# A change to a kernel

A Trainium2 kernel in Tile. Each change is traced through the code before it is run; then its result is given, and at the end why.

## The inputs

From the reference program:

~~~python
D_MODEL = 1024
BATCH = 1
SEQ = 512
DEPTH = 2
N_NSA_HEADS = 8
N_NSA_KV = 2
NSA_GROUP = N_NSA_HEADS // N_NSA_KV
N_SB_HEADS = 4
N_FOX_HEADS = 4
HEAD_DIM = D_MODEL // (N_NSA_HEADS + N_SB_HEADS + N_FOX_HEADS)
MIX_WIDTH = (N_NSA_HEADS + N_SB_HEADS + N_FOX_HEADS) * HEAD_DIM
ROPE_DIM = HEAD_DIM // 4
ROPE_THETA = 500000.0
CMP_BLOCK = 32
CMP_STRIDE = 16
CMP_HIDDEN = HEAD_DIM
SEL_BLOCK = 64
SEL_TOPK = 16
WINDOW = 512
Q_BLOCK = 128
SEL_Q_BLOCK = 32
MEM_LEN = 256
N_MEM_HEADS = 4
MEM_HEAD_DIM = 64
D_FF = 2816
CONV_WIDTH = 3
EPS = 1e-6
NSA_Q = N_NSA_HEADS * HEAD_DIM
NSA_KV = N_NSA_KV * HEAD_DIM
NSA_GATES = 3 * N_NSA_HEADS
SB_W = N_SB_HEADS * HEAD_DIM
FOX_W = N_FOX_HEADS * HEAD_DIM
IN_COLS = NSA_Q + 6 * NSA_KV + NSA_GATES + 3 * SB_W + 3 * FOX_W + N_FOX_HEADS
kernel_name = "hybrid_nsa_stickbreak_fox_block"
_drawn_inputs = setup_inputs
def setup_inputs(seed: int = 0) -> dict:
    key = jax.random.key(seed)
    ks = jax.random.split(key, 24)
    f32 = jnp.float32
    def nrm(k, shape, fan_in):
        return jax.random.normal(k, shape, f32) * fan_in ** -0.5
    def gain(k, shape):
        return 1.0 + 0.02 * jax.random.normal(k, shape, f32)
    L, Dh = CMP_BLOCK, HEAD_DIM
    MW = N_MEM_HEADS * MEM_HEAD_DIM
    return {
        "x": jax.random.normal(ks[0], (BATCH, SEQ, D_MODEL), f32),
        "mem": jax.random.normal(ks[1], (BATCH, MEM_LEN, D_MODEL), f32),
        "norm_mix": gain(ks[2], (DEPTH, D_MODEL)),
        "w_in": nrm(ks[3], (DEPTH, D_MODEL, IN_COLS), D_MODEL),
        "b_forget": 3.0 + 0.1 * jax.random.normal(ks[4], (DEPTH, N_FOX_HEADS), f32),
        "cmp_pe_k": 0.1 * jax.random.normal(ks[5], (DEPTH, L, Dh), f32),
        "cmp_pe_v": 0.1 * jax.random.normal(ks[6], (DEPTH, L, Dh), f32),
        "cmp_wk1": nrm(ks[7], (DEPTH, L, Dh, CMP_HIDDEN), L * Dh),
        "cmp_wk2": nrm(ks[8], (DEPTH, CMP_HIDDEN, Dh), CMP_HIDDEN),
        "cmp_wv1": nrm(ks[9], (DEPTH, L, Dh, CMP_HIDDEN), L * Dh),
        "cmp_wv2": nrm(ks[10], (DEPTH, CMP_HIDDEN, Dh), CMP_HIDDEN),
        "w_out": nrm(ks[11], (DEPTH, MIX_WIDTH, D_MODEL), MIX_WIDTH),
        "norm_cross": gain(ks[12], (DEPTH, D_MODEL)),
        "norm_mem": gain(ks[13], (DEPTH, D_MODEL)),
        "w_mq": nrm(ks[14], (DEPTH, D_MODEL, MW), D_MODEL),
        "w_mk": nrm(ks[15], (DEPTH, D_MODEL, MW), D_MODEL),
        "w_mv": nrm(ks[16], (DEPTH, D_MODEL, MW), D_MODEL),
        "w_mo": nrm(ks[17], (DEPTH, MW, D_MODEL), MW),
        "norm_ffn": gain(ks[18], (DEPTH, D_MODEL)),
        "w_up": nrm(ks[19], (DEPTH, D_MODEL, 2 * D_FF), D_MODEL),
        "conv_w": nrm(ks[20], (DEPTH, CONV_WIDTH, 2 * D_FF), CONV_WIDTH),
        "conv_b": 0.01 * jax.random.normal(ks[21], (DEPTH, 2 * D_FF), f32),
        "w_down": nrm(ks[22], (DEPTH, D_FF, D_MODEL), D_FF),
        "norm_final": gain(ks[23], (D_MODEL,)),
    }
def setup_inputs(seed=0):
    import zlib
    import numpy as np
    out = dict(_drawn_inputs(seed))
    spreads = {}
    factors = {'norm_mix': 3.871,
     'b_forget': 3.921,
     'cmp_pe_k': 8.0,
     'norm_cross': 8.0,
     'norm_mem': 8.0,
     'norm_ffn': 2.867,
     'conv_b': 5.663,
     'norm_final': 2.915}
    for name, (base, spread) in spreads.items():
        noise = np.random.default_rng([zlib.crc32(name.encode()), seed]).standard_normal(out[name].shape)
        drawn = base * np.exp(spread * noise) if base else spread * noise
        out[name] = __import__('jax').numpy.asarray(drawn.astype(out[name].dtype))
    for name, factor in factors.items():
        out[name] = (out[name] * factor).astype(out[name].dtype)
    return out
~~~

## The kernel

This version passes the check below. Parts that the changes do not touch are left out, as marked.

~~~python
import heapq
import re
from contextlib import ExitStack
import numpy as np
import concourse.bass as bass
import concourse.tile as tile
from concourse import mybir
from concourse._compat import with_exitstack
FT = mybir.dt.float32
FR = mybir.dt.float32r
BF = mybir.dt.bfloat16
AF = mybir.ActivationFunctionType
OP = mybir.AluOpType
AX = mybir.AxisListType
TABLED = (AF.Exp, AF.Ln, AF.Silu)
S = 512
D = 1024
L = 2
NF = 22
NH = 11
NSLOT, NW, NRAW = 67, 8, 6
WRAW = 560
EPS = 1e-6
NEG = -1e30
T_Q, T_KC, T_VC, T_KS, T_KW, T_QS, T_KSB, T_QF, T_KF = 0, 4, 5, 6, 7, 8, 10, 12, 14
FIRST = [T_KC, T_VC, T_Q, T_Q + 1]
FPART, FNUM = 4, 2
KORD = [0, 1, 2, 3, 6, 7, 4, 5]
NA, NB = 4, 7
WCJ = 8 // (8 - NB)
NT = 1
VPOS = 2
SPREAD = 0.65
C_ID, C_MQ, C_MT, C_TRI, C_TRU, C_CA, C_CM, C_HM, C_RW, C_BLK, C_END = (
    0, 128, 256, 512, 640, 1152, 1280, 1408, 1412, 1418, 1420)
class Buf:
    def __init__(self, plan, kind, shape, dtype, name, real=None):
        self.plan, self.kind, self.shape, self.dtype, self.name, self.real = plan, kind, list(shape), dtype, name, real
        self.log, self.last, self.left, self.bank, self.held, self.dram = [], -1, 0, False, False, False
        dims, st = [], 1
        for n in reversed(self.shape[1:]):
            dims.insert(0, (n, st))
            st *= n
        self.full = View(self, 0, self.shape[0], 0, dims, (), 4)
    def __getitem__(self, i):
        return self.full[i]
    def rearrange(self, *a, **k):
        return self.full.rearrange(*a, **k)
    def bitcast(self, d):
        return self.full.bitcast(d)
class View:
    def __init__(self, buf, p0, p1, off, dims, path, size):
        self.buf, self.p0, self.p1, self.off, self.dims, self.path = buf, p0, p1, off, dims, path
    def _make(self, p0, p1, off, dims, step):
        return View(self.buf, p0, p1, off, dims, self.path + (step,), 4)
    def __getitem__(self, idx):
        idx = idx if isinstance(idx, tuple) else (idx,)
        p0, p1, off = self.p0, self.p1, self.off
        dims, src = [], [(p1 - p0, None)] + list(self.dims)
        k = 0
        for i in idx:
            if i is None:
                dims.append((1, 0))
                continue
            n, st = src[k]
            if isinstance(i, slice):
                a, b, step = i.indices(n)
                if k == 0:
# ... lines 69 to 75 left out
            k += 1
        return self._make(p0, p1, off, dims + src[max(k, 1):], ("i", idx))
    def rearrange(self, pat, **kw):
        lhs, rhs = [[t.split() if t[0] != "(" else t[1:-1].split() for t in re.findall(r"\([^)]*\)|\S+", s)]
                    for s in pat.split("->")]
        size, stride = {}, {}
        for g, (n, st) in zip(lhs[1:], self.dims):
            known = int(np.prod([kw[t] for t in g if t in kw]))
            for t in reversed(g):
                size[t], stride[t] = kw.get(t, n // known), st
                st *= size[t]
        dims = []
        for g in rhs[1:]:
            dims.append((int(np.prod([size[t] for t in g])), stride[g[-1]]))
        return self._make(self.p0, self.p1, self.off, dims, ("r", pat, kw))
    def bitcast(self, d):
        return self._make(self.p0, self.p1, self.off, self.dims, ("b", d))
    def to_broadcast(self, shape):
        dims = [(n, 0 if o == 1 and n > 1 else st) for n, (o, st) in zip(shape[1:], self.dims)]
        return self._make(self.p0, self.p1, self.off, dims, ("t", shape))
    def size(self):
        return int(np.prod([n for n, _ in self.dims])) if self.dims else 1
    def area(self):
        if self.buf.bank:
            return 0, 128, 0, 1 << 30
        return self.p0, self.p1, self.off, self.off + sum((n - 1) * st for n, st in self.dims) + 1
    def ap(self):
        a = self.buf.real
        for s in self.path:
            a = (a[s[1]] if s[0] == "i" else a.rearrange(s[1], **s[2]) if s[0] == "r"
                 else a.bitcast(s[1]) if s[0] == "b" else a.to_broadcast(s[1]))
        return a
class Op:
    __slots__ = ("i", "eng", "fn", "cost", "tail", "deps", "after", "wait", "ready", "new", "bufs", "prio", "end", "name", "alts")
class Plan:
    PEN = {"ACT": 0, "DVE": 245, "POOL": 0, "SP": 0}
    LAG = {("PE", "PE"): 0, ("PE", "ACT"): 200, ("PE", "DVE"): 200, ("ACT", "ACT"): 150, ("ACT", "DVE"): 150,
           ("ACT", "POOL"): 180, ("DVE", "ACT"): 200, ("DVE", "DVE"): 128, ("DVE", "POOL"): 180, ("POOL", "DVE"): 50,
           ("POOL", "PE"): 170, ("POOL", "ACT"): 150, ("POOL", "POOL"): 65}
    def __init__(self, tc, caps):
        self.nc, self.caps = tc.nc, caps
        self.ops = []
        nc = self.nc
        self.engines = {"PE": nc.tensor, "ACT": nc.scalar, "DVE": nc.vector, "POOL": nc.gpsimd, "SP": nc.sync}
        self.bias = 0
    def buf(self, kind, shape, dtype, name):
        b = Buf(self, kind, shape, dtype, name)
        b.bank = kind == "ps"
        return b
    def fixed(self, tile_, shape, dtype, name):
        return Buf(self, None, shape, dtype, name, tile_)
    def add(self, eng, name, outs, ins, fn, cost, tail=0, alts=()):
        op = Op()
        op.alts = {eng: (fn, cost)}
        op.alts.update(alts)
        op.i, op.eng, op.fn, op.cost, op.tail, op.name = len(self.ops), eng, fn, cost, tail, name
        op.prio = op.i + self.bias
        op.deps, op.after, op.new, op.bufs, op.end = {}, [], [], [], None
        for views, wr in ((ins, False), (outs, True)):
            for v in views:
                b = v.buf
                if b not in op.bufs:
                    op.bufs.append(b)
                    if b.last < 0 and b.kind is not None:
                        op.new.append(b)
                    b.last = op.i
                    b.left += 1
                p0, p1, lo, hi = v.area()
                keep = []
                for e in b.log:
                    q, w, a0, a1, l, h = e
                    hit = a0 < p1 and p0 < a1 and l < hi and lo < h
                    if hit and (wr or w) and q is not op:
                        op.deps[q.i] = q
                    if not (wr and p0 <= a0 and a1 <= p1 and lo <= l and h <= hi):
                        keep.append(e)
                keep.append((op, wr, p0, p1, lo, hi))
                b.log = keep
        self.ops.append(op)
        return op
    def after(self, op, first):
        op.deps[first.i] = first
    def run(self):
# ... lines 159 to 211 left out
        def better(e, op, t):
            if len(op.alts) == 1:
                return False
            end = max(t, op.ready[e]) + op.alts[e][1] + self.PEN[e]
            for x, (_, c) in op.alts.items():
                if x != e and max(clock[x], op.ready[x]) + c + self.PEN[x] < end:
                    c += sum(ops[i].alts[x][1] for p, i in avail[x] if p < op.prio and not done[i])
                    if max(clock[x], op.ready[x]) + c + self.PEN[x] < end:
                        return True
            return False
# ... lines 222 to 252 left out
        while len(order) < len(ops):
            best = None
            for e in self.engines:
                c = pick(e)
                if c is not None and (best is None or c[0] < best[0]):
                    best = c + (e,)
            assert best is not None, "no instruction can go on"
            start, op, e = best
            op.eng = e
            op.fn, op.cost = op.alts[e]
            made[op.i] = [b for b in op.bufs if b.kind is not None and not b.held]
            for b in made[op.i]:
# ... lines 265 to 269 left out
                live[k].append(b)
            clock[e] = start + op.cost
            op.end = start + op.cost
            if op.tail:
                dma = max(dma, op.end + 640) + op.tail
# ... lines 275 to 291 left out
        for op in order:
            for b in made[op.i]:
                n, pool = self.caps[b.kind]
                b.real = pool.tile(b.shape, b.dtype, name=b.name, tag=b.kind, bufs=n)
            op.fn()
class Engine:
    def __init__(self, plan, key):
        self.plan, self.key, self.only = plan, key, False
    def _cost(self, name, out, ins, kw):
        n = max([out.size()] + [v.size() for v in ins if isinstance(v, View) and v.size() > 1])
        sbuf = not any(v.buf.bank for v in [out] + ins)
        if self.key == "ACT":
            views = isinstance(kw.get("scale"), View) + isinstance(kw.get("bias"), View)
            return (94 if sbuf else 51) + 0.833 * n + 95 * views + 91 * ("accum_out" in kw)
        if self.key == "DVE":
            fast = sbuf and name in ("tensor_copy", "tensor_scalar", "memset")
            return 62 + (0.52 if fast else 1.042) * n + 67 * any(isinstance(v, View) and v.size() == 1 for v in ins)
        return {"memset": 104, "scalar_tensor_tensor": 95, "tensor_tensor": 150}.get(name, 120) + {
            "memset": 0.3, "scalar_tensor_tensor": 1.39, "tensor_tensor": 2.1}.get(name, 3.4) * n
    def __getattr__(self, name):
        def call(out, *args, **kw):
            full = lambda v: v.full if isinstance(v, Buf) else v
            out = full(out)
            args = [full(a) for a in args]
            kw = {k: full(v) for k, v in kw.items()}
            outs, ins = [out], [a for a in args if isinstance(a, View)]
            for k, v in kw.items():
                if isinstance(v, View):
                    (outs if k == "accum_out" else ins).append(v)
            real = lambda v: v.ap() if isinstance(v, View) else v
            eng = self.plan.engines[self.key]
            def fn():
                return getattr(eng, name)(real(out), *[real(a) for a in args], **{k: real(v) for k, v in kw.items()})
            if name == "activation" and args[1] in TABLED:
                ins = ins + [self.plan.table.full]
            if name == "dma_start":
                src = args[0]
                outs = [v for v in outs if isinstance(v, View)]
                size = ins[0] if ins else out
                nbytes = size.size() * (size.p1 - size.p0) * 4
                near = outs and ins and not any(v.buf.dram for v in outs + ins)
                cost = 1000 if self.key == "POOL" else 650 if near else 475
                if self.only:
                    return name, outs, ins, fn, cost, nbytes / 355.0
                return self.plan.add(self.key, name, outs, ins, fn, cost, nbytes / 355.0)
            if name == "matmul":
                n = args[1].size()
                c = max(64, n) / 2.4
                if args[1].buf.dtype == FT or (args[1].buf.dtype == FR and n < 256):
                    c *= 4
                if not kw.get("start"):
                    ins = ins + [out]
                return self.plan.add("PE", name, outs, ins, fn, max(c, 104) + 3)
            if name == "transpose":
                return self.plan.add("PE", name, outs, ins, fn, 110)
            cost = self._cost(name, out, ins, kw)
            if self.only:
                return name, outs, ins, fn, cost, 0
            return self.plan.add(self.key, name, outs, ins, fn, cost)
        return call
class Any:
    def __init__(self, engines):
        self.engines = engines
    def _add(self, forms):
        done = []
        for e, name, args, kw in forms:
            eng = self.engines[e]
            eng.only = True
            done.append((e,) + getattr(eng, name)(*args, **kw))
            eng.only = False
        e, name, outs, ins, fn, cost, tail = done[0]
        return eng.plan.add(e, name, outs, ins, fn, cost, tail, {d[0]: (d[4], d[5]) for d in done[1:]})
    def dma(self, o, a, on=("SP", "POOL")):
        return self._add([(e, "dma_start", (o, a), {}) for e in on])
    def copy(self, o, a, on):
        return self._add([(e, "activation", (o, a, AF.Copy), {}) if e == "ACT" else (e, "tensor_copy", (o, a), {})
                          for e in on])
    def scale(self, o, a, r, on):
        return self._add([(e, "activation", (o, a, AF.Copy), {"scale": r}) if e == "ACT" else
                          (e, "tensor_scalar", (o, a, r, None), {"op0": OP.mult}) for e in on])
    def tt(self, o, a, b, op, on):
        return self._add([(e, "tensor_tensor", (o, a, b), {"op": op}) for e in on])
    def square(self, o, a, on):
        return self._add([(e, "activation", (o, a, AF.Square), {}) if e == "ACT" else
                          (e, "tensor_tensor", (o, a, a), {"op": OP.mult}) for e in on])
@with_exitstack
def tile_hybrid_trunk(ctx: ExitStack, tc: tile.TileContext, xT, memT, win_t, win_n0, win_n1, win_n2,
                      wout_a, wout_b, wout_c, wmq, wmk, wmv, wmo, wup, wdn, cw1, cw2k, cw2v, cpe, gains, gfin,
                      convp, bfg, cst, rope, out):
    nc = tc.nc
    sb = ctx.enter_context(tc.tile_pool(name="sb", bufs=1))
    ps = ctx.enter_context(tc.tile_pool(name="ps", bufs=1, space=bass.MemoryType.PSUM))
    dram = ctx.enter_context(tc.tile_pool(name="dram", bufs=1, space=bass.MemoryType.DRAM))
    plan = Plan(tc, {"slot": (NSLOT, sb), "w": (NW, sb), "raw": (NRAW, sb), "kcx": (1, sb),
                           "s32": (24, sb), "s128": (8, sb), "ps": (8, ps)})
    ve, se, te, gp, sy = [Engine(plan, k) for k in ("DVE", "ACT", "PE", "POOL", "SP")]
    an = Any({"DVE": ve, "ACT": se, "POOL": gp, "SP": sy})
    uid = [0]
    def nm(s):
        uid[0] += 1
        return f"{s}{uid[0]}"
    def slot(dt=FT, shape=(128, 512), name="s"):
        return plan.buf("slot", shape, dt, nm(name))
    def small(shape, dt=FT, name="m"):
        return plan.buf("s32" if int(np.prod(shape[1:])) <= 32 else "s128", shape, dt, nm(name))
    def const(shape, dt=FT, name="c"):
        n = nm(name)
        return plan.fixed(sb.tile(list(shape), dt, name=n, tag=n, bufs=1), shape, dt, n)
    def psum(tag, shape=(128, 512)):
        return plan.buf("ps", shape, FT, nm(tag))
    table = plan.table = const([1, 1], name="table")
    def load_table(name):
        plan.add("ACT", "table", [table.full], [], lambda: nc.scalar.preload_act_table_set(name), 1300)
    def f(ap):
        return ap.bitcast(FT)
    def mm(o, a, b, start=False, stop=False, on=False):
        te.matmul(o, a, b, start=start, stop=stop, skip_group_check=on)
    def load_w(src, n, shape, parts=None):
        h, l = [plan.buf("w", (128, n), FR, nm("w")).full for _ in range(2)]
        a, b = shape
        c = parts or -(-n // WRAW)
        if a == 1:
            cuts = [(src[:, :, k * b // c:(k + 1) * b // c], k * b // c, (k + 1) * b // c) for k in range(c)]
        else:
            cuts = [(src[:, k * a // c:(k + 1) * a // c], k * a // c * b, (k + 1) * a // c * b) for k in range(c)]
        def piece(v, c0, c1):
            def fn():
                raw = plan.buf("raw", (128, c1 - c0), FT, nm("wr"))
                sy.dma_start(raw, v)
                split(h[:, c0:c1], l[:, c0:c1], raw)
            return fn
        w = h.rearrange("p (a b) -> p a b", a=a), l.rearrange("p (a b) -> p a b", a=a)
        todo = [piece(*k) for k in cuts]
        if parts:
            return w, todo
        for t in todo:
            t()
        return w
    class Prefetch:
        def __init__(self, specs, ahead):
            self.specs, self.ahead, self.got = specs, ahead, {}
            self.n = 0
        def get(self, i):
            while self.n < min(len(self.specs), i + 1 + self.ahead):
                self.got[self.n] = load_w(*self.specs[self.n])
                self.n += 1
            return self.got.pop(i)
    cs = const([128, C_END], name="cst")
    gn = const([128, L, 4, 8], name="gains")
    gf = const([128, 8], name="gfin")
    cvp = const([128, L, 2 * NF, 4], name="conv")
    bft = const([128, L, 4], name="bft")
    ident = cs[:, C_ID:C_ID + 128]
    truf = cs[:, C_TRU:C_TRU + 512]
    cadd = cs[:, C_CA:C_CA + 128].rearrange("p (a n) -> p a n", a=4)
    cmul = cs[:, C_CM:C_CM + 128].rearrange("p (a n) -> p a n", a=4)
    hm = cs[:, C_HM:C_HM + 4]
    rows = [cs[:, C_RW + n:C_RW + n + 1] for n in range(6)]
    blk = cs[:, C_BLK:C_BLK + 2]
    identb = const([128, 128], BF, "identb")
    maskq = const([128, 512], FT, "maskq")
    maskt = const([128, 384], BF, "maskt")
    tri = const([128, 128], FR, "tri")
    onef = const([128, 128], FT, "onef")
    ones = const([128, 128], FR, "ones")
    nones = const([128, 128], FR, "nones")
    epst = const([128, 1], FT, "eps")
    rots = [const([128, S], FT, "rot") for _ in range(2)]
    def constants():
        ve.memset(onef, 1.0)
        ve.tensor_copy(ones, onef)
        ve.memset(epst, EPS)
        sy.dma_start(bft, bfg)
        sy.dma_start(cs, cst)
        ve.tensor_copy(identb, ident)
        gp.memset(maskq[:, 0:384], 0.0)
        ve.tensor_copy(maskq[:, 384:512], cs[:, C_MQ:C_MQ + 128])
        ve.tensor_copy(maskt[:, 0:256], cs[:, C_MT:C_MT + 256])
# ... lines 470 to 472 left out
        for t in rots:
            gp.memset(t, 0.0)
        sy.dma_start(cvp, convp)
        sy.dma_start(gf, gfin)
    xkeep = [plan.fixed(dram.tile([128, S], FT, name=f"xk{j}"), [128, S], FT, "xk") for j in range(8)]
    for b in xkeep:
# ... lines 479 to 481 left out
    def load_x(j):
        xs[j] = slot(name="x")
        sy.dma_start(xs[j], xsrc[j])
    ALL = slice(0, S)
    HALVES = (slice(0, S // 2), slice(S // 2, S))
    class Norm:
        def __init__(self, g):
            self.g, self.hi, self.lo = g, [None] * 8, [None] * 8
            self.acc, self.begun, self.r = None, set(), None
        def tile(self, j, t=ALL, square=True):
            x = xs[j]
            if self.hi[j] is None:
                self.hi[j], self.lo[j] = slot(FR, name="hh"), slot(FR, name="hl")
            hi, lo = self.hi[j][:, t], self.lo[j][:, t]
            an.scale(hi, x[:, t], self.g[:, j:j + 1], ("ACT", "DVE"))
            ve.scalar_tensor_tensor(lo, x[:, t], self.g[:, j:j + 1], f(hi), op0=OP.mult, op1=OP.subtract)
            if square:
                self.square(j, t)
        def square(self, j, t=ALL):
            x = xs[j]
            if self.acc is None:
                self.acc = slot(name="sa")
            if t.stop not in self.begun:
                self.begun |= {t.stop, S // 2} if t == ALL else {t.stop}
                an.square(self.acc[:, t], x[:, t], ("ACT",))
                return
            sq = slot(name="sq")
            an.square(sq[:, t], x[:, t], ("ACT",))
            an.tt(self.acc[:, t], self.acc[:, t], sq[:, t], OP.add, ("DVE", "POOL"))
        def rstd(self, t=ALL):
            if self.acc is None:
                for j in range(8):
                    self.square(j)
            if self.r is None:
                self.r = slot(name="rstd")
            rstd_bcast([self.acc[:, t]], t.stop - t.start, self.r[:, t])
            return self.r
    class Final:
        def __init__(self):
            self.acc, self.sq, self.xg, self.parts = None, {}, {}, None
        def tile(self, j, t):
            x = xs[j]
# ... lines 524 to 530 left out
            else:
                an.tt(self.acc, self.acc, sq, OP.add, ("DVE", "POOL"))
            self.xg[j] = slot(name="xg")
            an.scale(self.xg[j], x, gf[:, j:j + 1], ("ACT", "DVE"))
        def finish(self, t):
            if not self.parts:
                h, l = slot(FR, name="ah"), slot(FR, name="al")
                ve.tensor_copy(h, self.acc)
                ve.tensor_tensor(l, self.acc, f(h), op=OP.subtract)
                self.parts, self.r = [h, l], slot(name="rstd")
            ss, r = psum("acc")[:, t], self.r[:, t]
            for p in self.parts:
                mm(ss, ones, p[:, t], start=p is self.parts[0])
            for j in range(8 - NT, 8):
                mm(ss, onef, self.sq[j, t.start], stop=j == 7)
            se.activation(r, ss, AF.Ln, bias=epst, scale=1.0 / D)
            se.activation(r, r, AF.Exp, scale=-0.5)
            plan.bias += 10000
            for j in range(0, 8, 2):
                y = slot(shape=(128, 2, 256), name="y")
                for c in range(2):
                    if j + c < 8 - NT:
                        an.tt(y[:, c], self.xg[j + c][:, t], r, OP.mult, ("DVE", "POOL"))
                    else:
                        ve.scalar_tensor_tensor(y[:, c], xs[j + c][:, t], gf[:, j + c:j + c + 1], r, op0=OP.mult, op1=OP.mult)
                an.dma(out[:, j:j + 2, t], y, ("SP", "ACT"))
            plan.bias -= 10000
    def rstd_bcast(parts, n, r=None):
        ss = psum("acc")
        k = 0
        for p in parts:
            h = slot(FR, name="ah")
            l = slot(FR, name="al")
            ve.tensor_copy(h[:, :n], p)
            ve.tensor_tensor(l[:, :n], p, f(h[:, :n]), op=OP.subtract)
            for t in (h, l):
                mm(ss[:, :n], ones, t[:, :n], start=k == 0, stop=k == 2 * len(parts) - 1)
                k += 1
        if r is None:
            r = slot(name="rstd")[:, :n]
        se.activation(r, ss[:, :n], AF.Ln, bias=epst, scale=1.0 / D)
        se.activation(r, r, AF.Exp, scale=-0.5)
        return r
    def rstd_nat(parts, nt):
        ss = psum("acc")
        for t in range(nt):
            for i, p in enumerate(parts):
                mm(ss[:, t:t + 1], p[:, t * 128:(t + 1) * 128], onef[:, 0:1], start=i == 0, stop=i == len(parts) - 1)
        r = small([128, nt], name="rn")
        se.activation(r, ss[:, :nt], AF.Ln, bias=epst, scale=1.0 / D)
        se.activation(r, r, AF.Exp, scale=-0.5)
        return r
    def proj_k(o, w, h, k, n, start, stop):
        mm(o, w[0][:, k], h[0][k], start=start)
        mm(o, w[0][:, k], h[1][k])
        mm(o, w[1][:, k], h[0][k], stop=stop)
    def split(hi, lo, src, scale=None):
        v = src.full if isinstance(src, Buf) else src
        on = ("DVE",) if v.buf.bank else ("DVE", "POOL")
        if scale is None:
            an.copy(hi, src, ("ACT", "DVE"))
            an.tt(lo, src, f(hi), OP.subtract, on)
        else:
            se.activation(hi, src, AF.Copy, scale=scale)
            ve.scalar_tensor_tensor(lo, src, scale, f(hi), op0=OP.mult, op1=OP.subtract)
    def stack(src):
        a = slot(FR, name="sta")
        b = slot(FR, name="stb")
        split(a[0:64], a[64:128], src[0:64])
        split(b[64:128], b[0:64], src[64:128])
        return a, b
    def dup(src, scale=None, n=S):
        res = []
        for i in range(2):
# ... lines 605 to 617 left out
    mkeep = [[plan.fixed(dram.tile([128, 512], FT, name=f"mk{i}_{c}"), [128, 512], FT, "mk") for c in range(8)]
# ... lines 619 to 650 left out
    def mem_load(i):
        hh, hl = [], []
        for c in range(4):
            hi, lo = slot(FR, name="mh"), slot(FR, name="ml")
            sy.dma_start(f(hi), mkeep[i][2 * c])
            sy.dma_start(f(lo), mkeep[i][2 * c + 1])
            for a in range(2):
                hh.append(hi[:, a * 256:a * 256 + 256])
                hl.append(lo[:, a * 256:a * 256 + 256])
        return hh, hl
    def mem_k(i, hh, hl):
        kd = []
        for j in range(2):
            w = load_w(wmk[i, j], 1024, (8, 128))
            o = psum("pj")
            for k in range(8):
                proj_k(o[:, :256], w, (hh, hl), k, 256, k == 0, k == 7)
            kd += dup(o[:, :256], 0.125, 256)
        return kd
# ... lines 670 to 684 left out
    def nat_evac(o, v, r, nh):
        an.scale(v, o[:, :64 * nh], r, ("ACT", "DVE"))
    def softmax_rows(Sps, P, off, w, sums, nmx):
        se.activation(P[:, off:off + w], Sps, AF.Exp, bias=nmx, accum_out=sums)
    def inv_sum(sums, gate):
        r = small([128, 4], name="rs")
        ve.tensor_scalar(r, sums, 1e-30, None, op0=OP.max)
        ve.reciprocal(r, r)
        if gate is not None:
            ve.tensor_tensor(r, r, gate, op=OP.mult)
        return r
    def causal_pair(heads, acc_get, first, last, done):
        st = [{}, {}]
        def s0(u):
            q, q2, kd, _, gate = heads[u]
            Ps = [slot(name="P") for _ in range(3)]
            P = {3: Ps[0], 2: Ps[1][:, 0:384], 0: Ps[1][:, 384:512], 1: Ps[2][:, 0:256]}
# ... lines 702 to 722 left out
        def s1(u):
            P = st[u]["P"]
            st[u]["pt"] = []
            for blocks in ([(0, i) for i in range(4)], [(1, i) for i in (1, 2, 3)], [(3, 3), (2, 2), (2, 3)]):
                t = psum("T")
                n = len(blocks) * 128
                for b, (kt, i) in enumerate(blocks):
                    te.transpose(t[:, b * 128:b * 128 + 128], P[i][:, kt * 128:kt * 128 + 128], ident)
                p = slot(name="pt")
                an.copy(p[:, :n], t[:, :n], ("ACT", "DVE"))
                st[u]["pt"].append(p)
        def s2():
            acc = acc_get()
            for kt, (b, o) in enumerate(((0, 0), (1, 0), (2, 128), (2, 0))):
                c0 = kt * 128
                for u in range(2):
                    mm(acc[64 * u:64 * u + 64, c0:512], heads[u][3](kt), st[u]["pt"][b][:, o:o + 512 - c0],
                       start=first and kt == 0, stop=last and kt == 3, on=True)
            if done is not None:
                done(acc)
        return [[lambda: s0(0), lambda: s0(1)], [lambda: s1(0), lambda: s1(1)], [s2]]
    def cross_map(q, kd, vt, vi, tok, done):
        st = {}
        def s0():
            P = slot(name="cp")
# ... lines 748 to 764 left out
        def s1():
            P = st["P"]
            hi, lo = slot(FR, name="cph"), slot(FR, name="cpl")
            st["pt"] = hi, lo
            t = psum("T")
            for kt in range(2):
                for c in range(2):
                    te.transpose(t[:, kt * 256 + c * 128:kt * 256 + c * 128 + 128],
                                 P[:, c * 256 + kt * 128:c * 256 + kt * 128 + 128], ident)
            split(hi, lo, t)
        def s2():
            acc = psum("acc")
            hi, lo = st["pt"]
            for kt in range(2):
                for n_, t in enumerate((hi, lo)):
                    mm(acc[:, :256], vt[kt][:, vi], t[:, kt * 256:kt * 256 + 256], start=kt == 0 and n_ == 0, stop=kt == 1 and n_ == 1)
            done(acc[:, :256])
# ... lines 782 to 838 left out
        def s2():
            acc = psum("acc")
            for kt in range(4):
                g, o, c0, w = seg[kt]
                c1 = kt * 128
                for u in range(2):
                    mm(acc[64 * u:64 * u + 64, c1:], heads[u][2](kt), st[u]["pt"][g][:, o + c1 - c0:o + w],
                       start=kt == 0, stop=kt == 3, on=True)
            done(acc)
        return [[lambda: s0(0), lambda: s0(1)], [lambda: s1(0), lambda: s1(1)], [s2]]
    class OPair:
        def __init__(self, put, tok=ALL, dst=None):
            self.put, self.n, self.tok, self.dst = put, 0, tok, dst
        def done(self, half):
            def fn(acc):
                if self.dst is None:
                    self.dst = slot(FR, name="oh"), slot(FR, name="ol")
                if self.n == 0:
                    self.src = slot(name="os")
                o = self.src[:, self.tok]
                r, o_ = (slice(0, 64), slice(64, 128)) if half == 0 else (slice(64, 128), slice(0, 64))
                t = slot(name="ot")[:, self.tok]
                an.copy(t[r], acc[o_], ("ACT", "DVE"))
                ve.tensor_tensor(o[r], acc[r], t[r], op=OP.add)
                self.n += 1
                if self.n == 2:
                    split(*[x[:, self.tok] for x in self.dst], o)
                    self.put(*self.dst)
            return fn
    class Filler:
        def __init__(self):
            self.jobs, self.done = [], set()
        def add(self, name, gen, cost, ready=None):
            self.jobs.append([name, gen, cost, ready])
        def cost(self):
            return sum(j[2] for j in self.jobs)
        def step(self):
            job = next((j for j in self.jobs if j[3] is None or j[3]()), None)
            if job is None:
                return None
            try:
                c = next(job[1])
                job[2] -= c
                return c
            except StopIteration:
                self.jobs.remove(job)
                self.done.add(job[0])
                return 0
        def pump(self, ns):
            while ns > 0:
                c = self.step()
                if c is None:
                    return
                ns -= c
        def require(self, name):
            while name not in self.done and any(j[0] == name for j in self.jobs):
                self.step()
        def drain(self):
            while self.jobs:
                assert self.step() is not None
# ... lines 899 to 917 left out
    def layer(i, nrm):
        W = {}
        R = {}
        fill = Filler()
        def setup():
            if i == 0:
                constants()
            R["r"] = nrm.rstd()
            R["rn"] = rstd_nat([nrm.acc], 4)
            cr, sr = slot(name="cr"), slot(name="sr")
            for a, t in enumerate((cr, sr)):
                sy.dma_start(t, rope[:, a])
                ve.tensor_tensor(t, t, R["r"], op=OP.mult)
            R["cs"] = cr, sr
        h = (nrm.hi, nrm.lo)
        ropen = [0]
        def interleave(kx, a, b, op):
            for g in range(2):
                for par in range(2):
                    av, bv = [t[64 * g:64 * g + 64].rearrange("p (n h l) -> p l h n", l=2, h=8)[:, par] for t in (a, b)]
                    ve.tensor_tensor(kx[64 * par:64 * par + 64, :, 32 * g:32 * g + 32], av, bv, op=op)
# ... lines 939 to 952 left out
        def job_t(tl, evac):
            w = first.pop((i, tl), None) or load_w(win_t[i, tl], 1024, (8, 128))
            yield 0
            o = psum("pj")
            for k in range(8):
                proj_k(o, w, h, k, S, k == 0, k == 7)
                yield 650
            if "r" not in R:
                setup()
            evac(o)
        def plain(o, scale=1.0):
            t = slot(name="pl")
            ve.scalar_tensor_tensor(t, o, scale, R["r"], op0=OP.mult, op1=OP.mult)
            return t
        def job_n(name, src, width, nh, tail):
            ws = [load_w(src[i, :, 4 * c:4 * c + 4], 4 * width, (4, width)) for c in range(2)]
            yield 0
# ... lines 970 to 1025 left out
        def gate_tail(t, o):
            if t == 0:
                R["g"] = small([128, 4, 24], name="g")
                R["nrn"] = small([128, 4], name="nrn")
                ve.tensor_scalar(R["nrn"], R["rn"], -1.0, None, op0=OP.mult)
            if t < 4:
                se.activation(R["g"][:, t], o[:, 256:280], AF.Exp, scale=R["nrn"][:, t:t + 1])
                return
            g = R["g"]
            ve.tensor_scalar(g, g, 1.0, None, op0=OP.add)
            ve.reciprocal(g, g)
        def gate(hd, t):
            return lambda: R["g"][:, :, hd * 3 + t]
        def comp(which):
            def fn(o):
                kx = plan.buf("kcx", (128, 8, 66), FT, nm("kcx"))
                an.dma(kx[:, :, 64:66], cpe[i, which])
                w1 = []
                for c in range(2):
                    w = slot(FT, (128, 4, 128), name="cw1")
                    sy.dma_start(w, cw1[i, which, :, 4 * c:4 * c + 4])
                    w1.append(w)
                w2 = small([128, 128], name="w2")
                if which == 0:
                    sy.dma_start(w2[0:64], cw2k[i])
                    rope_evac(o, kx)
                else:
                    sy.dma_start(w2[0:64, 0:64], cw2v[i])
                    interleave(kx, o, R["r"], OP.mult)
                R["cx", which] = kx, w1, w2
# ... lines 1056 to 1125 left out
            def s1():
                t = psum("T")
                for i_ in range(4):
                    te.transpose(t[:, i_ * 128:i_ * 128 + 128], st["s"][:, i_].rearrange("p b n -> p (b n)"), ident)
                x = slot(name="pc")
                an.copy(x, t, ("ACT", "DVE"))
                R["pc", g] = x
            return [s0, s1]
        def acc_cmp(p, cell):
            def fn():
                g, a = divmod(p, 2)
                acc = psum("acc")
                r = slice(64 * a, 64 * a + 64)
                mm(acc, R["vc"][g][r].rearrange("p a d -> p (a d)"), R["pc", g][r], start=True, on=True)
                cell.append(acc)
                return acc
            return fn
        OT = {}
        def ev_sbq(p):
            def fn(o):
                W["sq", 2 * p], W["sq", 2 * p + 1] = dup(plain(o, 0.125))
            return fn
        def ev_sbk(p):
            def fn(o):
                W["sk", 2 * p], W["sk", 2 * p + 1] = stack(plain(o))
            return fn
        def ev_fq(p):
            def fn(o):
                qs = stack(plain(o))
                for a, q in enumerate(qs):
                    r, o_ = (slice(0, 64), slice(64, 128)) if a == 0 else (slice(64, 128), slice(0, 64))
                    q2 = slot(FR, name="q2")
                    an.copy(q2[r], f(q[r]), ("ACT", "DVE"))
                    an.copy(q2[o_], f(fst["T"][0][o_]), ("ACT", "DVE"))
                    W["fq", 2 * p + a] = q, q2
            return fn
        def ev_fk(p):
            def fn(o):
                t = plain(o, 0.125)
                for a in range(2):
                    r, o_ = (slice(0, 64), slice(64, 128)) if a == 0 else (slice(64, 128), slice(0, 64))
                    hi, lo = slot(FR, name="dh"), slot(FR, name="dl")
                    split(hi[r], lo[r], t[r])
                    an.dma(f(hi[o_]), f(hi[r]))
                    hd = 2 * p + a
                    an.scale(lo[o_], f(fst["T"][1][o_]), hm[o_, hd:hd + 1], ("ACT", "DVE"))
                    W["fk", hd] = hi, lo
            return fn
        def ev_q(p):
            def fn(o):
                W["q", 2 * p], W["q", 2 * p + 1] = stack(rope_evac(o))
            return fn
        def ev_k(name):
            def fn(o):
                W[name] = dup(rope_evac(o, scale=0.125))
            return fn
        TC, NC_ = 5200, 10900
# ... lines 1183 to 1205 left out
        def late(make, reqs):
            cell = []
            def stage(d, n):
                def fn():
                    if not cell:
                        cell.append(make())
                    cell[0][d][n]()
                return fn
            items.append(([[stage(0, 0), stage(0, 1)], [stage(1, 0), stage(1, 1)], [stage(2, 0)]], reqs))
        def out(k):
            def fn(acc):
                OT[k] = slot(FR, name="oh"), slot(FR, name="ol")
                split(*OT[k], acc)
            return fn
        def value(name, c):
            return lambda kt: W[name][kt][:, 64 * c:64 * c + 64]
# ... lines 1222 to 1238 left out
        nrm2 = Norm(gn[:, i, 1])
        def job_wo(src, k0, k1):
            for j in range(8):
                w = load_w(src[i, j], (k1 - k0) * 128, (k1 - k0, 128))
                if k0 == 0:
                    load_x(j)
# ... lines 1245 to 1253 left out
        def have(k0, k1):
            return lambda: all(KORD[k] in OT for k in range(k0, k1))
# ... lines 1256 to 1259 left out
        def add_product(w, wide, o_, nrm, split_):
            for t in split_:
                for j in range(8):
                    o = psum(("pj", "S")[j % 2])[:, :t.stop - t.start]
                    b, c = divmod(j, wide)
                    s_ = slice(c * 128, c * 128 + 128)
                    for k, (hi, lo) in enumerate(o_):
                        mm(o, w[b][0][:, k, s_], hi[:, t], start=k == 0)
                        mm(o, w[b][0][:, k, s_], lo[:, t])
                        mm(o, w[b][1][:, k, s_], hi[:, t], stop=k == len(o_) - 1)
                    ve.tensor_tensor(xs[j][:, t], xs[j][:, t], o, op=OP.add)
                    nrm.tile(j, t)
# ... lines 1272 to 1278 left out
        for t in HALVES:
# ... lines 1280 to 1282 left out
                    oj = o[:, 256 * j:256 * j + 256]
                    mm(oj, ws[j][0][:, k], nrm2.hi[k][:, t], start=k == 0)
                    mm(oj, ws[j][0][:, k], nrm2.lo[k][:, t])
                    mm(oj, ws[j][1][:, k], nrm2.hi[k][:, t], stop=k == 7)
            r2 = nrm2.rstd(t)
            for j in range(2):
                ve.tensor_tensor(qt[j][:, t], o[:, 256 * j:256 * j + 256], r2[:, t], op=OP.mult)
                a, b = qm[j]
                split(a[0:64, t], a[64:128, t], qt[j][0:64, t])
                split(b[64:128, t], b[0:64, t], qt[j][64:128, t])
        om = [(slot(FR, name="oh"), slot(FR, name="ol")) for _ in range(2)]
        citems = []
        for t in HALVES:
            for p in range(2):
                op = OPair(lambda hi, lo: None, t, om[p])
                for a in range(2):
                    hd = 2 * p + a
                    citems.append((cross_map(qm[p][a], kd[hd], mv, hd, t, op.done(a)), ["v"] if len(citems) == VPOS else []))
        fill.add("v", mem_v(i, *mh, mv), 0)
        run_items(citems, fill, lead=0, spread=0)
        fill.drain()
        nrm3 = Norm(gn[:, i, 3])
        wm = [load_w(wmo[i, b], 1024, (2, 512)) for b in range(2)]
        add_product(wm, 4, om, nrm3, HALVES)
        nxt = Norm(gn[:, i + 1, 0]) if i + 1 < L else Final()
        r3 = None
        for half in range(2):
            gt = []
            specs = []
            for j in range(half * NH, half * NH + NH):
                specs += [(wup[i, j], 1024, (8, 128)), (wup[i, NF + j], 1024, (8, 128))]
            for n_ in range(8):
                specs += [(wdn[i, half, n_, :, 0:6], 768, (6, 128)), (wdn[i, half, n_, :, 6:11], 640, (5, 128))]
            pf = Prefetch(specs, 2)
            for jj in range(NH):
                j = half * NH + jj
                cv = []
                os_, ws = [psum(("pj", "S")[v]) for v in range(2)], [None, None]
                for t in HALVES if j == 0 else (ALL,):
                    for v in range(2):
                        if t.start == 0:
                            ws[v] = pf.get(2 * jj + v)
                        for k in range(8):
                            o = os_[v][:, t]
                            mm(o, ws[v][0][:, k], nrm3.hi[k][:, t], start=k == 0)
                            mm(o, ws[v][0][:, k], nrm3.lo[k][:, t])
                            mm(o, ws[v][1][:, k], nrm3.hi[k][:, t], stop=k == 7)
                if r3 is None:
                    for t in HALVES:
                        r3 = nrm3.rstd(t)
                    load_table("silu_and_others")
                for v in range(2):
                    o = os_[v]
                    u, t = slot(name="u"), slot(name="cv")
                    cp = cvp[:, i, v * NF + j]
                    ve.tensor_tensor(u, o, r3, op=OP.mult)
                    se.activation(t, u, AF.Identity, scale=cp[:, 2:3], bias=cp[:, 3:4])
                    ve.scalar_tensor_tensor(t[:, 1:], u[:, :511], cp[:, 1:2], t[:, 1:], op0=OP.mult, op1=OP.add)
                    ve.scalar_tensor_tensor(t[:, 2:], u[:, :510], cp[:, 0:1], t[:, 2:], op0=OP.mult, op1=OP.add)
                    if v == 0:
                        se.activation(t, t, AF.Silu)
                    cv.append(t)
                hi, lo = slot(FR, name="gh"), slot(FR, name="gl")
                ve.tensor_tensor(cv[0], cv[0], cv[1], op=OP.mult)
                split(hi, lo, cv[0])
                gt.append((hi, lo))
            last = range(8 - NT if half == 1 else 8, 8)
            for ns, toks in [((n_,), (ALL,)) for n_ in range(last.start)] + [(last, HALVES)]:
                ws = {(n_, c): pf.get(2 * NH + 2 * n_ + c) for n_ in ns for c in range(2)}
                for t in toks:
                    for n_ in ns:
# ... lines 1354 to 1361 left out
                        if half == 1:
                            nxt.tile(n_, t)
# ... lines 1364 to 1367 left out
            if half == 1 and i + 1 < L:
                for n_ in range(8):
                    sy.dma_start(xkeep[n_], xs[n_])
                    xsrc[n_] = xkeep[n_]
        if i + 1 < L:
# ... lines 1373 to 1377 left out
    for tl in FIRST:
        first[0, tl], p = load_w(win_t[0, tl], 1024, (8, 128), FPART)
        pieces += p
    sy.dma_start(gn, gains)
    for j in range(8):
        load_x(j)
        nrm.tile(j, square=False)
# ... lines 1385 to 1391 left out
    with tc.manual_schedule():
        plan.run()
def _coltiles(w):
    l, k, c = w.shape
    return w.reshape(l, k // 128, 128, c // 128, 128).transpose(0, 3, 2, 1, 4)
def _nat(w):
    l, k, c = w.shape
    return w.reshape(l, k // 128, 128, c).transpose(0, 2, 1, 3)
# ... lines 1400 to 1460 left out
def kernel(**inputs):
# ... lines 1462 to 1465 left out
    for n, a in enumerate(_pack(inputs)):
        a = np.ascontiguousarray(a)
        arrays[f"in_{n}_dram"] = a
        args.append(nc.dram_tensor(f"in_{n}_dram", a.shape, mybir.dt.from_np(a.dtype), kind="ExternalInput").ap())
    args.append(nc.dram_tensor("out_0_dram", (128, 8, S), FT, kind="ExternalOutput").ap())
# ... lines 1471 to 1476 left out
~~~

## The check

Each version is built for the chip and then run in the instruction-level simulator with its race detector on. The run must end, and the outputs must be finite and agree with the reference within bounds. A version can fail by a data race, a semaphore race, a deadlock, NaN or inf, wrong values, a read of memory that it has not written, or a refusal by the build. The simulator fills memory that was never written with NaN and refuses most reads of bytes that still belong to an earlier tile. Tile gives a tile its slot at its first write; tiles of one tag take their slots in the order in which the code first writes them, while other ready work may be reordered; a deadlock over slots is found when the kernel is built.

## Change 1, to the kernel above

~~~diff
--- before.py
+++ after.py
@@ -18,8 +18,7 @@
 L = 2
 NF = 22
 NH = 11
-NSLOT, NW, NRAW = 67, 8, 6
-WRAW = 560
+NSLOT, NW, NRAW = 62, 12, 6
 EPS = 1e-6
 NEG = -1e30
 T_Q, T_KC, T_VC, T_KS, T_KW, T_QS, T_KSB, T_QF, T_KF = 0, 4, 5, 6, 7, 8, 10, 12, 14
@@ -330,7 +329,7 @@
                 size = ins[0] if ins else out
                 nbytes = size.size() * (size.p1 - size.p0) * 4
                 near = outs and ins and not any(v.buf.dram for v in outs + ins)
-                cost = 1000 if self.key == "POOL" else 650 if near else 475
+                cost = 560 if self.key == "POOL" else 650 if near else 475
                 if self.only:
                     return name, outs, ins, fn, cost, nbytes / 355.0
                 return self.plan.add(self.key, name, outs, ins, fn, cost, nbytes / 355.0)
@@ -409,23 +408,21 @@
     def load_w(src, n, shape, parts=None):
         h, l = [plan.buf("w", (128, n), FR, nm("w")).full for _ in range(2)]
         a, b = shape
-        c = parts or -(-n // WRAW)
-        if a == 1:
-            cuts = [(src[:, :, k * b // c:(k + 1) * b // c], k * b // c, (k + 1) * b // c) for k in range(c)]
-        else:
-            cuts = [(src[:, k * a // c:(k + 1) * a // c], k * a // c * b, (k + 1) * a // c * b) for k in range(c)]
-        def piece(v, c0, c1):
-            def fn():
-                raw = plan.buf("raw", (128, c1 - c0), FT, nm("wr"))
-                sy.dma_start(raw, v)
-                split(h[:, c0:c1], l[:, c0:c1], raw)
-            return fn
         w = h.rearrange("p (a b) -> p a b", a=a), l.rearrange("p (a b) -> p a b", a=a)
-        todo = [piece(*k) for k in cuts]
         if parts:
-            return w, todo
-        for t in todo:
-            t()
+            def piece(c):
+                def fn():
+                    s_ = slice(c * n // parts, (c + 1) * n // parts)
+                    raw = plan.buf("raw", (128, n // parts), FT, nm("wr"))
+                    sy.dma_start(raw, src[:, c * a // parts:(c + 1) * a // parts])
+                    split(h[:, s_], l[:, s_], raw)
+                return fn
+            return w, [piece(c) for c in range(parts)]
+        gp.dma_start(w[0], src)
+        for c in range(2):
+            s_ = slice(c * n // 2, (c + 1) * n // 2)
+            se.activation(l[:, s_], f(h[:, s_]), AF.Copy, scale=-1.0)
+        gp.dma_start(w[1], src, accum_op=OP.add)
         return w
     class Prefetch:
         def __init__(self, specs, ahead):
@@ -1313,7 +1310,7 @@
                 specs += [(wup[i, j], 1024, (8, 128)), (wup[i, NF + j], 1024, (8, 128))]
             for n_ in range(8):
                 specs += [(wdn[i, half, n_, :, 0:6], 768, (6, 128)), (wdn[i, half, n_, :, 6:11], 640, (5, 128))]
-            pf = Prefetch(specs, 2)
+            pf = Prefetch(specs, 4)
             for jj in range(NH):
                 j = half * NH + jj
                 cv = []
~~~

### Trace

**Step 1. The hunks.**
- Constants: `NSLOT, NW, NRAW` go from 67, 8, 6 to 62, 12, 6, and `WRAW` is removed. Tags `slot`, `w` and `raw` are touched.
- `Engine.call`: the POOL DMA cost estimate goes from 1000 to 560.
- `load_w`: the `parts` path cuts by `n // parts`. The other path becomes a GpSimd DMA into `w[0]`, two ScalarE writes of `-h` into `l`, and an accumulating GpSimd DMA into `w[1]`.
- FFN `Prefetch(specs, 2)` becomes `Prefetch(specs, 4)`.
- No PSUM bank changes, and no semaphore is written by hand.

**Step 2. SBUF space.** Is there room for four more `w` tiles? The widest load that can be inferred is `job_n` with `4 * width`. `gate_tail` reads `o[:, 256:280]`, so width 280 gives n = 1120 and 4480 bytes. The removed `WRAW = 560`, half of 1120, agrees.
- slot 62 × 2048 = 126976; w 12 × 4480 = 53760; raw 6 × 1024 = 6144. Sum 186880.
- kcx 2112, s32 24 × 128 = 3072, s128 8 × 512 = 4096. Sum 196160.
- cst 5680 (5696 padded), gains 256, gfin 32, conv 1408, bft 32. Sum 203584.
- identb 256, maskq 2048, maskt 768, tri 512, three ones tiles 1536, two rots 4096. Sum 212800.
- eps and table, 32 each when padded: 212864.

The Trainium skill's SBUF page gives 224 KiB less 16 KiB of descriptor scratch, about 208 KiB or 212992 bytes. That leaves 128 bytes. Against the passing version the change is −10240 + 17920 − 7296 = +384. The total fits on the printed allocations, but an allocation in a left-out line could upset it. The margin is a residual risk.

**Step 3. The `parts` path.** `FIRST` calls with n = 1024, a = 8, parts = 4. Trip c = 0 takes columns 0:256 and rows 0:2; c = 2 takes 512:768 and rows 4:6; c = 3 takes 768:1024 and rows 6:8. `raw` has 256 columns, and the source slice is `[128, 2, 128]`, the same element count. `piece(c)` binds c as an argument, so the closures do not share the last value. `s_` is local to each `fn`. The old arithmetic gave the same cuts, so this place closes.

**Step 4. First DMA.** `gp.dma_start(w[0], src)` writes float32r from a float32 input. Is that legal on this queue? The DMA page says that a float32r destination always casts and that a cast needs SWDGE, issued from GpSimd. The destination is SBUF. Shapes: `win_t[i, tl]` after `_coltiles` is `[128, 8, 128]`, and `w[0]` is rearranged to `(a b)` = (8, 128). `wdn[..., 0:6]` meets (6, 128), and `6:11` meets (5, 128). The `win_n` slice of four rows meets (4, width). Uneven 5-row loads now need no cut. Legal and fully covering.

**Step 5. The negation.** `se.activation(l[:, s_], f(h[:, s_]), AF.Copy, scale=-1.0)` runs for columns 0:n/2 and n/2:n. For n = 640 these are 0:320 and 320:640; for 1120, 0:560 and 560:1120. All n are even, so every byte of `l` is written. `h` holds rounded float32r, so its negation is exact. The recorded read of `h` hits the DMA's write in `b.log`, so `op.deps` holds the load. `AF.Copy` is not in `TABLED`, and the skill says copy appears in every table set. This closes.

**Step 6. Accumulating DMA.** `gp.dma_start(w[1], src, accum_op=OP.add)` reads and writes `l`. Does the planner omit the read and so lose order? `src` is a raw AP, so `ins` is empty, but `w[1]` is in `outs`. With `wr` true, each overlapping entry is a dependency, so both halves' ACT writes precede it. Tile tracks the actual write and adds the waits, including DMA completion. The DMA page warns that an accumulate may lose another write to the same bytes in between. Here the earlier writers are two completed ACTs, and no other writer of `l` runs until its slot is released. Later matmuls read `w[1]` after this write. No race appears.

Result: l = −h + src = src − h, rounded to float32r, which is what `split` computed. Swapping the order of the two terms does not change the residue. Per-element accumulation and casting are both SWDGE features in the skill. It does not say whether both may be combined in one float32r DMA, so some refusal risk remains.

**Step 7. Operand plumbing.** `accum_op` is not a `View`, so it passes through `kw` unchanged. `near` is falsy because `ins` is empty, giving cost 560. `size` becomes `out`, which is a View. Any `w` of a DMA destination is rebuilt by `ap()` through the `"r"` step. The new cost changes only estimates and thus the chosen order and, for ops with `alts` such as `an.dma` and `an.tt`, the chosen engine, since dependencies are separate.

**Step 8. Prefetch and `w` slots.** Is 12 enough? `get(0)` loads specs 0 to 4, or 10 tiles. `get(1)` loads spec 5 while `ws[0]` is still needed, making 12. At jj = 5, `get(10)` reaches 14 and `get(11)` reaches 15: pairs 10 to 15, again 12. In the down projection, `get(22)` and `get(23)` hold 22 to 27. The last token block gets 36 and 37, where the list ends. The j = 0 two-half loop reuses pairs 0 and 1 and needs no more than 12.

Could later `h` tiles take all slots before older `l` tiles? The first writes of one tag stay in the order in which the planner makes the tiles, so whether a later `h` can overtake an older `l` is decided there. The deciding `room` and `pick` code is left out. `FIRST` holds four pairs, 8 of 12.

**Step 9. `slot` at 62.** In FFN half 1 the visible live set is 8 `xs`, 16 normalized tiles, up to 22 `gt`, one `r3`, and about six temporaries, 53 in all. During the down projection the old normalized tiles have been released while `nxt` takes 16. That stays below 62. The attention peak depends on `run_items`, `dup` and other left-out lines, so it cannot be counted. A slot deadlock is possible but no printed line forces one.

**Step 10. Weighing.** No certain fault was found. The riskiest new access is the accumulating read and write of `l`, closed by `op.deps[q.i] = q` for its `outs`, together with Tile's own waits. Remaining risks, in the order met: the build's attention peak with 62 slots, the 128-byte space margin, and acceptance of a float32r accumulating DMA. The forecast is a pass.

Verdict before the run: it passes the check (chance of passing: 73 in 100).

### Result

The version passed the check. It also gave the right result on a Trainium2 chip.

## Why change 1 passed

A near version was refused by the build:

~~~text
ValueError: Not enough space for pool "sb" with 214.375 kb per partition, max_allocated=0 in MemoryType.SB. There was 207.8740234375 kb per partition left
  Pool allocated at kernel.py:381
  line 1469, in kernel: tile_hybrid_trunk(tc, *args)
~~~

From that version to this one:

~~~diff
--- before.py
+++ after.py
@@ -19,5 +19,5 @@
 NF = 22
 NH = 11
-NSLOT, NW, NRAW = 66, 12, 6
+NSLOT, NW, NRAW = 62, 12, 6
 EPS = 1e-6
 NEG = -1e30
~~~

It could most easily have broken on SBUF space. `NW` rises from 8 to 12 while `sb` was already nearly full. The line that keeps it right is `NSLOT, NW, NRAW = 62, 12, 6`.

The message for the near version says that `sb` wants 214.375 kb per partition with 207.8740234375 kb left. The two versions differ only in 66 against 62 slots. A slot is 512 four-byte values, 2 kb, so four fewer save 8 kb. The total becomes 206.375 kb, under the limit by about 1.499 kb (1535 bytes).

The smaller raw buffers help too: with `WRAW` gone, the printed raw pieces are 256 columns wide instead of up to 560.

The rule, that a pool's tags must together fit the space left, is in the message. The SBUF page gives the rough figure, 224 KiB less 16 KiB of descriptor scratch.

The new arithmetic holds as well. `l` is filled with −h by two ScalarE writes, the accumulating DMA adds `src`, and `op.deps` records those writes before it. The DMA page assigns cast and accumulate to GpSimd. The chip run gave the right result.

The trace in hindsight. Step 2 decided the case, though its sum was wrong. "That leaves 128 bytes" is false: the message implies 211328 bytes used of 212863, so 1535 remain. The sum 212864 is 1536 too high, and would exceed the true limit by one byte. The printed lines do not show which tag was overcounted; the full 128 bytes assumed for each `s32` tile is one unproved term.

Step 7: "`near` is falsy because `ins` is empty, giving cost 560" has the wrong reason. `near` is falsy and the cost is 560, but the cost does not come from `near`: `560 if self.key == "POOL"` is tested first.

Steps 8 and 9 left slot order and the attention peak to left-out lines (`room`, `pick`, `run_items`, `dup`). The passing build settles those doubts for 62 slots and 12 weight tiles. The chip result also settles step 6's doubt about the float32r accumulating DMA.

To carry over. When a change trades slot counts between tags of one SBUF pool, add up every tag against the exact space the build leaves, and mark assumed tile widths as assumptions. When weights are split by an accumulating DMA, check that the writes of its starting value come before it.
